# A change to a kernel

A Trainium2 kernel in Tile for eight cores. Each change is traced through the code before it is run; then its result is given, and at the end why.

## The inputs

From the reference program:

~~~python
D_MODEL = 1024
BATCH = 1
SEQ = 512
DEPTH = 2
CHUNK = 64
Q_BLOCK = 128
N_MIXERS = 2
N_CONV_LAYERS = (DEPTH + 1) // 2
N_ATTN_LAYERS = DEPTH // 2
CONV_WIDTH = 31
N_HEADS = 8
HEAD_DIM = D_MODEL // N_HEADS // 2
V_DIM = 2 * HEAD_DIM
N_GROUPS = 4
EXPERTS_PER_GROUP = 8
N_EXPERTS = N_GROUPS * EXPERTS_PER_GROUP
TOP_K = 2
D_EXPERT = D_MODEL // 2
ROW_BLOCK = 256
EPS = 1e-6
kernel_name = "hybrid_conv_diffattn_hmoe"
_drawn_inputs = setup_float32
def setup_float32(seed: int = 0) -> dict:
    key = jax.random.key(0)
    ks = iter(jax.random.split(key, 32))
    f32 = jnp.float32
    def nrm(shape, scale):
        return jax.random.normal(next(ks), shape, f32) * scale
    def gain(shape):
        return 1.0 + nrm(shape, 0.02)
    D, NC, NA = D_MODEL, N_CONV_LAYERS, N_ATTN_LAYERS
    return {
        "x": nrm((BATCH, SEQ, D), 1.0),
        "norm1_g": gain((DEPTH, D)),
        "norm2_g": gain((DEPTH, D)),
        "conv_w_in": nrm((NC, D, 2 * D), D ** -0.5),
        "conv_b_in": nrm((NC, 2 * D), 0.02),
        "conv_dw": nrm((NC, CONV_WIDTH, D), CONV_WIDTH ** -0.5),
        "conv_dw_b": nrm((NC, D), 0.02),
        "conv_ln_g": gain((NC, D)),
        "conv_ln_b": nrm((NC, D), 0.02),
        "conv_w_out": nrm((NC, D, D), D ** -0.5),
        "conv_b_out": nrm((NC, D), 0.02),
        "attn_w_qkv": nrm((NA, D, 3 * D), D ** -0.5),
        "attn_q_g": gain((NA, HEAD_DIM)),
        "attn_k_g": gain((NA, HEAD_DIM)),
        "attn_lq1": nrm((NA, HEAD_DIM), 0.1),
        "attn_lk1": nrm((NA, HEAD_DIM), 0.1),
        "attn_lq2": nrm((NA, HEAD_DIM), 0.1),
        "attn_lk2": nrm((NA, HEAD_DIM), 0.1),
        "attn_subln_g": gain((NA, V_DIM)),
        "attn_w_o": nrm((NA, D, D), D ** -0.5),
        "moe_w_grp": nrm((DEPTH, D, N_GROUPS), D ** -0.5),
        "moe_b_grp": nrm((DEPTH, N_GROUPS), 0.01),
        "moe_w_exp": nrm((DEPTH, D, N_EXPERTS), D ** -0.5),
        "moe_b_exp": nrm((DEPTH, N_EXPERTS), 0.01),
        "moe_w1": nrm((DEPTH, N_EXPERTS, D, D_EXPERT), D ** -0.5),
        "moe_w3": nrm((DEPTH, N_EXPERTS, D, D_EXPERT), D ** -0.5),
        "moe_w2": nrm((DEPTH, N_EXPERTS, D_EXPERT, D), D_EXPERT ** -0.5),
    }
def setup_float32(seed=0):
    import zlib
    import numpy as np
    out = dict(_drawn_inputs(seed))
    spreads = {}
    factors = {'attn_q_g': 4.045,
     'attn_k_g': 3.078,
     'attn_lq1': 5.234,
     'attn_subln_g': 2.832,
     'moe_b_grp': 8.0,
     'moe_b_exp': 3.95}
    for name, (base, spread) in spreads.items():
        noise = np.random.default_rng([zlib.crc32(name.encode()), seed]).standard_normal(out[name].shape)
        drawn = base * np.exp(spread * noise) if base else spread * noise
        out[name] = __import__('jax').numpy.asarray(drawn.astype(out[name].dtype))
    for name, factor in factors.items():
        out[name] = (out[name] * factor).astype(out[name].dtype)
    return out
def setup_inputs():
    return {k: jnp.asarray(v).astype(jnp.bfloat16) for k, v in setup_float32(0).items()}
~~~

## The kernel

This version passes the check below. Parts that the changes do not touch are left out, as marked.

~~~python
import math
import concourse.bass as bass
import concourse.tile as tile
from concourse import mybir
from concourse.kernels.custom_comms.mesh import (
    tile_mesh_allgather_device,
    tile_mesh_alltoall_device,
)
F32 = mybir.dt.float32
BF = mybir.dt.bfloat16
FH = mybir.dt.float16
I32 = mybir.dt.int32
AF = mybir.ActivationFunctionType
OP = mybir.AluOpType
AX = mybir.AxisListType
E8 = ("core_a", "core_b", "hbm")
GROUPS = [list(range(8))]
EPS = 1e-6
LAM_INIT = 0.8 - 0.6 * math.exp(-0.3)
ENGINES = [getattr(mybir.EngineType, n) for n in ("Pool", "Activation", "PE", "DVE", "SP")]
CW = 31
NDVE = 7
CAP = 64
D = 1024
K8 = 8
def input_shard_spec():
    return {
        "moe_w1": (None, E8, None, None),
        "moe_w3": (None, E8, None, None),
        "moe_w2": (None, E8, None, None),
        "conv_dw": (None, None, E8),
        "conv_dw_b": (None, E8),
    }
SET_EXP = "natural_log_exp_and_others"
SET_SILU = "silu_and_others"
SET_SIG = "sigmoid_and_others"
class Act:
    def __init__(self, tc):
        self.tc, self.nc = tc, tc.nc
        self.since, self.pre = [], None
    def _order(self, a, b):
        self.tc.add_manual_dep(
            a.ins,
            b.ins.name,
            mybir.DependencyInfo(mybir.DependencyClass.NoSync, mybir.DependencyReason.DATA),
            reason="activation table",
        )
    def table(self, name):
        i = self.nc.scalar.preload_act_table_set(name)
        for p in self.since + ([self.pre] if self.pre is not None else []):
            self._order(i, p)
        self.since, self.pre = [], i
    def fence(self):
        self.since, self.pre = [], None
    def _add(self, i):
        if self.pre is not None:
            self._order(i, self.pre)
        self.since.append(i)
        return i
    def activation(self, *a, **k):
        return self._add(self.nc.scalar.activation(*a, **k))
    def copy(self, *a, **k):
        return self._add(self.nc.scalar.copy(*a, **k))
class Kern:
    def __init__(self, tc, ins, outs):
        self.tc, self.nc, self.ins, self.out = tc, tc.nc, ins, outs[0]
        self.act = Act(tc)
        self.wq = []
    def ps(self, shape, dt=F32, name="p"):
        return self.psA.tile(shape, dt, tag="p", name=name)
    def pss(self, shape, dt=F32, name="s"):
        return self.psB.tile(shape, dt, tag="s", bufs=1, name=name)
    def rstd(self, out, ss, n):
        nc = self.nc
        lt = self.tmp.tile(list(out.shape), F32, tag="lnt%d" % out.free_size(), name="lnt")
        self.act.activation(lt[:], ss, AF.Ln, bias=self.eps[: out.shape[0], :], scale=1.0 / n)
        self.act.activation(out, lt[:], AF.Exp, scale=-0.5)
    def warm(self, src, n, after=None):
        for i in range(n):
            m = self.nc.tensor.matmul(self.wps[:, 0 : src.free_size()], self.ones128[:], src, start=True, stop=True)
            if after is not None:
                self.order(m, after)
    def order(self, a, b):
        self.tc.add_manual_dep(
            a.ins,
            b.ins.name,
            mybir.DependencyInfo(mybir.DependencyClass.NoSync, mybir.DependencyReason.DATA),
            reason="order",
        )
    def build(self):
        tc, nc, ins = self.tc, self.nc, self.ins
        from contextlib import ExitStack
        with ExitStack() as st:
            P = lambda name, bufs: st.enter_context(tc.sbuf_pool(name=name, bufs=bufs))
# ... lines 95 to 100 left out
            self.wps = self.psB.tile([128, 512], F32, tag="warm", name="wps")
# ... lines 102 to 106 left out
    def setup(self):
        tc, nc, ins = self.tc, self.nc, self.ins
        c = self.const
        scr = self.wpool.tile([128, 12288], BF, tag="w", name="scr")
# ... lines 111 to 113 left out
        sa = self.big.tile([128, 4096], BF, tag="a8", bufs=1, name="sa")
        sb = self.big.tile([128, 4096], BF, tag="b8", bufs=1, name="sb")
# ... lines 116 to 122 left out
        self.junk = self.big.tile([128, 2, D], BF, tag="xg", name="junk")
        for t in range(4):
            nc.sync.dma_start(out=self.x_all[:, t, :], in_=ins["x"][0, t * 128 : (t + 1) * 128, :])
        pid = nc.sync.partition_id()
        self.pid = pid
        def ident(dt, name):
            t = c.tile([128, 128], dt, name=name)
            nc.gpsimd.memset(t[:], 1.0)
            nc.gpsimd.affine_select(
                out=t[:], in_=t[:], compare_op=OP.is_equal, fill=0.0, base=0, pattern=[[-1, 128]], channel_multiplier=1
            )
            return t
        self.ones128 = c.tile([128, 128], BF, name="ones128")
        nc.vector.memset(self.ones128[:], 1.0 / 128)
        self.zero = c.tile([128, 512], BF, name="zero")
# ... lines 138 to 140 left out
        rows = self.rows = c.tile([128, 128], BF, name="rows")
        rowb = self.rowb = c.tile([128, 128], BF, name="rowb")
        nc.vector.memset(rows[:], 0.0)
        nc.vector.memset(rowb[:], 0.0)
        r = lambda ap: ap.rearrange("(k p) -> k p", p=128)
        g = nc.gpsimd
        a = nc.scalar
        a.dma_start(out=rows[0:8, :], in_=r(ins["norm1_g"][0, :]))
        a.dma_start(out=rows[26:57, :], in_=ins["conv_dw"][0, :, :])
        a.dma_start(out=rows[57:58, :], in_=ins["conv_dw_b"][0:1, :])
        nc.sync.dma_start(out=rowb[24:25, :], in_=ins["conv_b_in"][0:1, bass.ds(pid * 128, 128)])
        nc.sync.dma_start(out=rowb[25:26, :], in_=ins["conv_b_in"][0:1, bass.ds(pid * 128 + 1024, 128)])
        self.id_f = ident(F32, "id_f")
        g.dma_start(out=rowb[8:16, :], in_=r(ins["conv_ln_g"][0, :]))
        g.dma_start(out=rowb[16:24, :], in_=r(ins["conv_ln_b"][0, :]))
        for i in range(2):
            g.dma_start(out=rowb[58:59, i * 64 : i * 64 + 64], in_=ins["attn_q_g"][0:1, :])
            g.dma_start(out=rowb[59:60, i * 64 : i * 64 + 64], in_=ins["attn_k_g"][0:1, :])
        g.dma_start(out=rowb[60:61, :], in_=ins["attn_subln_g"][0:1, :])
        for l in range(2):
            g.dma_start(out=rowb[64 + 8 * l : 72 + 8 * l, :], in_=r(ins["norm2_g"][l, :]))
        self.w_in = self.big.tile([128, K8, 256], BF, tag="Y", name="w_in")
        wv = ins["conv_w_in"][0].rearrange("(k p) n -> p k n", p=128)
        pida = nc.scalar.partition_id()
        nc.scalar.dma_start(out=self.w_in[:, :, 128:256], in_=wv[:, :, bass.ds(pida * 128 + 1024, 128)])
        nc.scalar.dma_start(out=self.w_in[:, :, 0:128], in_=wv[:, :, bass.ds(pida * 128, 128)])
        self.xo = c.tile([128, 512], BF, name="xo")
        for h in range(2):
            nc.sync.dma_start(
                out=self.xo[h * 64 : h * 64 + 64, :],
                in_=ins["x"][0, bass.ds(pid * 64, 64), h * 512 : h * 512 + 512],
            )
        self.w_out = self.big.tile([128, K8, D], BF, tag="wo", name="w_out")
        for k in range(K8):
            self.wload(self.w_out[:, k, :], ins["conv_w_out"][0, k * 128 : k * 128 + 128, :])
        def bc(vec, name, dma=nc.gpsimd.dma_start):
            t = c.tile([128, 512], BF, name=name)
            for h in range(2):
                dma(
                    out=t[h * 64 : h * 64 + 64, :],
                    in_=vec[:, h * 512 : h * 512 + 512].to_broadcast([64, 512]),
                )
            return t
        self.b_out = bc(ins["conv_b_out"][0:1, :], "b_out")
        self.g2 = [bc(ins["norm2_g"][0:1, :], "g2_0"), None]
        self.wr, self.br = [None, None], [None, None]
        def router(l, dma=nc.gpsimd.dma_start):
            w = self.tmp.tile([128, K8, 64], BF, tag=("hTo", "sqq")[l], bufs=l + 1, name="wr%d" % l)[:, :, 0:36]
            dma(out=w[:, :, 0:4], in_=ins["moe_w_grp"][l].rearrange("(k p) n -> p k n", p=128))
            dma(out=w[:, :, 4:36], in_=ins["moe_w_exp"][l].rearrange("(k p) n -> p k n", p=128))
            b = c.tile([128, 36], BF, name="br%d" % l)
            dma(out=b[:, 0:4], in_=ins["moe_b_grp"][l : l + 1, :].to_broadcast([128, 4]))
            dma(out=b[:, 4:36], in_=ins["moe_b_exp"][l : l + 1, :].to_broadcast([128, 32]))
            self.br[l] = b
            self.wr[l] = w
        router(0)
        def late(after):
            def dma(**k):
                i = nc.gpsimd.dma_start(**k)
                tc.add_manual_dep(
                    i.ins,
                    after.ins.name,
                    mybir.DependencyInfo(mybir.DependencyClass.Sync, mybir.DependencyReason.DATA),
                    reason="quiet time",
                )
            self.g1 = bc(ins["norm1_g"][1:2, :], "g1", dma)
            self.lv = c.tile([128, 4, 64], BF, name="lv")
            for i, n in enumerate(["attn_lq1", "attn_lk1", "attn_lq2", "attn_lk2"]):
                dma(out=self.lv[:, i, :], in_=ins[n][0:1, :].to_broadcast([128, 64]))
            router(1, dma)
            self.g2[1] = bc(ins["norm2_g"][1:2, :], "g2_1", dma)
            self.router_gain(1)
        self.late = late
        self.wqkv = c.tile([128, K8, 384], BF, name="wqkv")
        self.eps = c.tile([128, 1], F32, name="eps")
        nc.vector.memset(self.eps[:], EPS)
        self.mean_w = c.tile([128, 128], BF, name="mean_w")
        nc.vector.memset(self.mean_w[:], 1.0 / 1024)
        self.id_h = ident(FH, "id_h")
        self.ones_f = c.tile([128, 128], F32, name="ones_f")
        nc.vector.memset(self.ones_f[:], 1.0)
        self.msq_w = c.tile([128, 128], BF, name="msq_w")
        nc.vector.memset(self.msq_w[:], 0.25)
        self.pair = c.tile([128, 128], F32, name="pair")
        idf = self.id_f
        nc.vector.tensor_copy(self.pair[:], idf[:])
        nc.vector.tensor_copy(self.pair[0:64, 64:128], idf[0:64, 0:64])
        nc.vector.tensor_copy(self.pair[64:128, 0:64], idf[64:128, 64:128])
        self.E = c.tile([128, 64], BF, name="E")
        for p0 in (0, 64):
            nc.vector.tensor_copy(self.E[p0 : p0 + 64, :], idf[p0 : p0 + 64, p0 : p0 + 64])
        self.U = c.tile([128, 128], BF, name="U")
        self.ones0 = c.tile([128, 128], BF, name="ones0")
        nc.gpsimd.memset(self.U[:], 1.0)
        for h in range(2):
            s = self.U[:, h * 64 : h * 64 + 64]
            nc.gpsimd.affine_select(
                out=s, in_=s, compare_op=OP.is_ge, fill=0.0, base=-1, pattern=[[1, 64]], channel_multiplier=-1
            )
        nc.vector.memset(self.ones0[0:64, :], 1.0)
        nc.vector.memset(self.ones0[64:128, :], 0.0)
        self.blk64 = c.tile([128, 128], BF, name="blk64")
        nc.vector.memset(self.blk64[:], 0.0)
        for i in range(2):
            nc.vector.memset(self.blk64[i * 64 : i * 64 + 64, i * 64 : i * 64 + 64], 1.0 / 64)
        self.iota1 = c.tile([128, CAP], FH, name="iota1")
        nc.gpsimd.iota(self.iota1[:], [[1, CAP]], base=1, channel_multiplier=0, allow_small_or_imprecise_dtypes=True)
        self.mL = c.tile([128, 128], BF, name="mL")
        self.mR = c.tile([128, 64], BF, name="mR")
        nc.gpsimd.memset(self.mL[:], 0.0)
        for c0 in range(2):
            nc.gpsimd.memset(self.mL[c0 * 64 : c0 * 64 + 1, 0:64], 1.0)
        nc.gpsimd.memset(self.mR[:], -1e30)
    def wload(self, out, in_, after=None):
        i = self.nc.sync.dma_start(out=out, in_=in_)
        if after is not None:
            self.tc.add_manual_dep(
                i.ins,
                after.ins.name,
                mybir.DependencyInfo(mybir.DependencyClass.Sync, mybir.DependencyReason.DATA),
                reason="exchange first",
            )
        elif len(self.wq) >= 4:
            self.tc.add_manual_dep(
                i.ins,
                self.wq[-4].ins.name,
                mybir.DependencyInfo(mybir.DependencyClass.Sync, mybir.DependencyReason.DATA),
                reason="weights in flight",
            )
        self.wq.append(i)
    def load_experts(self, l):
        ins = self.ins
        res = []
        for e in range(4):
            w = self.wpool.tile([128, 12288], BF, tag="w", name="w%d%d" % (l, e))
# ... lines 276 to 279 left out
        def chunks():
            for e in range(4):
                for wt, n, step in zip(res[e], ("moe_w1", "moe_w3", "moe_w2"), (2, 2, 1)):
                    src = ins[n][l, e].rearrange("(k p) f -> p k f", p=128)
                    for k in range(0, wt.shape[1], step):
                        after = yield
                        self.wload(wt[:, k : k + step, :], src[:, k : k + step, :], after)
# ... lines 287 to 289 left out
    def issue(self, it, n, after=None):
        left = 4
        for _ in range(n):
            try:
                it.send(after)
            except StopIteration:
                return
            left -= 1
            if left == 0:
                after = None
    def conv(self):
        tc, nc, ins = self.tc, self.nc, self.ins
        c, tmp = self.const, self.tmp
        self.act.table(SET_EXP)
        xT = self.xT
        for t in range(4):
            tp = self.ps([128, 8, 128], BF, name="tpx")
            for k in range(K8):
                nc.tensor.transpose(tp[:, k, :], self.x_all[:, t, k * 128 : k * 128 + 128], self.id_bf[:])
            nc.vector.tensor_copy(xT[:, :, t * 128 : t * 128 + 128], tp[:])
        tp = self.pss([128, 128], BF, name="tp")
        lastt = nc.tensor.transpose(tp[:], self.rows[:], self.id_bf[:])
        cols = self.cols = c.tile([128, 128], F32, name="cols")
# ... lines 313 to 319 left out
        NPE = CW - NDVE
        tap2 = c.tile([128, 2, NPE, 2], BF, name="tap2")
        nc.vector.tensor_copy(tap2[:], tq[:, :, 26 + NDVE : 26 + CW].unsqueeze(3).to_broadcast([128, 2, NPE, 2]))
        whi, wlo = self.wg[:, 0], self.wg[:, 1]
        for k in range(K8):
            self.whi_last = self.act.activation(
                whi[:, k, :], self.w_in[:, k, :], AF.Copy, scale=self.c_g1[:, k : k + 1]
# ... lines 327 to 330 left out
        ss = c.tile([128, 4], F32, name="ssx")
        rs = c.tile([128, 4], F32, name="rsx")
        for t in range(4):
            i = self.act.activation(self.junk[:, t % 2, :], self.x_all[:, t, :], AF.Square, accum_out=ss[:, t : t + 1])
            if t == 3:
                self.order(i, self.whi_last)
        self.rstd(rs[:], ss[:], D)
        pa = self.ps([128, 512], name="pa")
        pg = self.ps([128, 512], name="pg")
        mains = ((pg, slice(128, 256)), (pa, slice(0, 128)))
        for p, cs in mains:
            for k in range(K8):
                if p is pg and k == 6:
                    prs = self.ps([128, 512], name="prs")
                    rr4 = tmp.tile([128, 4, 128], F32, tag="f512", bufs=4, name="rr4")
# ... lines 346 to 355 left out
        self.dg = self.big.tile([128, 2 * NPE, 64], BF, tag="pp", name="dg")
# ... lines 357 to 361 left out
        )
        self.order(dgi, lastw)
        tp = self.pss([128, 128], BF, name="tpb")
        nc.tensor.transpose(tp[:], self.rowb[:], self.id_bf[:])
        colb = c.tile([128, 128], F32, name="colb")
# ... lines 367 to 369 left out
        self.qg = c.tile([128, 1], F32, name="qg")
        nc.vector.tensor_scalar(self.qg[:], colb[:, 58:59], 0.125, None, op0=OP.mult)
        self.kg = colb[:, 59:60]
        self.sg = c.tile([128, 1], F32, name="sg")
        nc.vector.tensor_scalar(self.sg[:], colb[:, 60:61], 1.0 - LAM_INIT, None, op0=OP.mult)
        rsb = tmp.tile([128, 512], F32, tag="f512", bufs=4, name="rsb")
        self.act.copy(rsb[:], prs[:])
        self.act.table(SET_SIG)
        self.warm(self.zero[:], 7, lastp)
        gv = tmp.tile([128, 512], F32, tag="f512", bufs=4, name="gv")
        av = tmp.tile([128, 512], F32, tag="f512", bufs=4, name="av")
        sg = tmp.tile([128, 512], F32, tag="f512", bufs=4, name="sg")
        self.W0, self.it0 = self.load_experts(0)
        self.issue(self.it0, 14)
        PAD = CW - 1
        u32 = self.u32
        uA, uB = self.uhi, self.ulo
        for u in (u32, uA, uB):
            nc.vector.memset(u[:, 0:PAD], 0.0)
        for q in range(2):
            sl = slice(q * 256, q * 256 + 256)
            su = slice(PAD + q * 256, PAD + q * 256 + 256)
            nc.vector.tensor_tensor(gv[:, sl], pg[:, sl], rsb[:, sl], op=OP.mult)
            self.act.activation(sg[:, sl], gv[:, sl], AF.Sigmoid, bias=colb[:, 25:26])
        for q in range(2):
            sl = slice(q * 256, q * 256 + 256)
            su = slice(PAD + q * 256, PAD + q * 256 + 256)
            nc.vector.tensor_tensor(av[:, sl], pa[:, sl], rsb[:, sl], op=OP.mult)
            nc.vector.scalar_tensor_tensor(
                u32[:, su], av[:, sl], colb[:, 24:25], sg[:, sl], op0=OP.add, op1=OP.mult
            )
            lo, hi = slice(0, 64), slice(64, 128)
            self.act.copy(uA[lo, su], u32[lo, su])
            self.act.copy(uB[hi, su], u32[hi, su])
            nc.vector.tensor_tensor(uA[hi, su], u32[lo, su], uA[lo, su], op=OP.subtract)
            lastb = nc.gpsimd.tensor_tensor(uB[lo, su], u32[hi, su], uB[hi, su], op=OP.subtract)
        self.colb = colb
        self.order(self.router_gain(0), lastb)
        acc = tmp.tile([128, 512], F32, tag="f512", bufs=4, name="acc")
        nc.vector.tensor_scalar(
            acc[:], u32[:, 0:512], self.cols[:, 26:27], self.cols[:, 57:58], op0=OP.mult, op1=OP.add
        )
        for j in range(1, NDVE):
            self.last_tap = nc.vector.scalar_tensor_tensor(
                acc[:], u32[:, j : j + 512], self.cols[:, 26 + j : 27 + j], acc[:], op0=OP.mult, op1=OP.add
            )
        vs, vr = self.vs, self.vr
        for ch in range(2):
            pc = self.ps([128, 256], name="pc%d" % ch)
            for j in range(NDVE, CW):
                for hh, u in enumerate((uA, uB)):
                    nc.tensor.matmul(
                        pc[hh * 64 : hh * 64 + 64, :],
                        self.dg[:, hh * NPE + j - NDVE, :],
                        u[:, j + ch * 256 : j + ch * 256 + 256],
                        start=j == NDVE,
                        stop=j == CW - 1,
                        skip_group_check=True,
                    )
            cs = slice(ch * 256, ch * 256 + 256)
            nc.vector.tensor_tensor(vs[:].rearrange("p s t -> p (s t)")[:, cs], pc[:], acc[:, cs], op=OP.add)
        tile_mesh_alltoall_device(tc, vr[:], vs[:], replica_groups=GROUPS)
        self.act.table(SET_EXP)
        vh, sq = self.vh, self.sq
        i = nc.vector.tensor_copy(vh[:], vr[:])
        self.issue(self.it0, 13, i)
        self.act.activation(sq[:], vr[:], AF.Square, scale=1.0 / 16)
        pm = self.pss([128, 64], name="pm")
        pq = self.ps([128, 64], name="pq")
        for k in range(8):
# ... lines 440 to 443 left out
        mean = tmp.tile([128, 64], F32, tag="mean", bufs=1, name="mean")
        nm2 = tmp.tile([128, 64], F32, tag="nm2", bufs=1, name="nm2")
        var = tmp.tile([128, 64], F32, tag="var", bufs=1, name="var")
        rl = tmp.tile([128, 64], F32, tag="rl", bufs=1, name="rl")
        nc.vector.tensor_copy(mean[:], pm[:])
        nc.vector.scalar_tensor_tensor(nm2[:], mean[:], -1.0, mean[:], op0=OP.mult, op1=OP.mult)
        nc.vector.tensor_tensor(var[:], pq[:], nm2[:], op=OP.add)
        lt = tmp.tile([128, 64], F32, tag="lt64", bufs=1, name="lt64")
        lv = nc.vector.tensor_scalar(var[:], var[:], 0.0, EPS, op0=OP.max, op1=OP.add)
        self.act.activation(lt[:], var[:], AF.Ln)
        self.act.activation(rl[:], lt[:], AF.Exp, scale=-0.5)
        self.act.table(SET_SILU)
        z = tmp.tile([128, 8, 64], F32, tag="f512", bufs=4, name="z")
        zi = nc.vector.tensor_tensor(z[:], vr[:], mean[:].unsqueeze(1).to_broadcast([128, 8, 64]), op=OP.subtract)
        self.order(zi, lv)
        s32 = tmp.tile([128, 8, 64], F32, tag="f512", bufs=4, name="s32")
        shi, slo = self.shi, self.slo
        py = self.ps([128, 512], name="py")
        for k in range(8):
            nc.vector.scalar_tensor_tensor(
                z[:, k, :], z[:, k, :], self.c_lng[:, k : k + 1], rl[:], op0=OP.mult, op1=OP.mult
            )
            self.act.activation(s32[:, k, :], z[:, k, :], AF.Silu, bias=self.c_lnb[:, k : k + 1])
        for k in range(0, 8, 2):
            sl = slice(k, k + 2)
            nc.vector.tensor_copy(shi[:, sl, :], s32[:, sl, :])
            nc.vector.tensor_tensor(slo[:, sl, :], s32[:, sl, :], shi[:, sl, :], op=OP.subtract)
        self.act.table(SET_EXP)
        self.proj(py, [shi, slo], self.w_out)
        xb = tmp.tile([128, 512], F32, tag="f512", bufs=4, name="xb")
        nc.gpsimd.tensor_tensor(xb[:], self.xo[:], self.b_out[:], op=OP.add)
        self.xr = c.tile([128, 512], F32, name="xr")
        for i in range(2):
            cs = slice(i * 256, i * 256 + 256)
            nc.vector.tensor_tensor(self.xr[:, cs], py[:, cs], xb[:, cs], op=OP.add)
    def router_gain(self, l):
        w = self.const.tile([128, K8, 36], F32, name="wrg%d" % l)
        i = self.nc.gpsimd.tensor_tensor(
            w[:],
            self.wr[l],
            self.colb[:, 64 + 8 * l : 72 + 8 * l].unsqueeze(2).to_broadcast([128, K8, 36]),
            op=OP.mult,
        )
        self.wr[l] = w
        return i
    def proj(self, py, parts, w):
        nc = self.nc
        n, first = len(parts), None
        for k in range(8):
            for i, s in enumerate(parts):
                for h in range(2):
                    m = nc.tensor.matmul(
                        py[h * 64 : h * 64 + 64, :],
                        s[:, k, :],
                        w[:, k, h * 512 : h * 512 + 512],
                        start=k == 0 and i == 0,
                        stop=k == 7 and i == n - 1,
                        skip_group_check=True,
                    )
                    first = first or m
        return first
    def norm_own(self, g, name):
        nc, tmp = self.nc, self.tmp
        ss = tmp.tile([128, 2], F32, tag="ss1", name="ss1")
        junk = tmp.tile([128, 512], BF, tag="junk5", bufs=1, name="junk5")
        pt = self.pss([128, 1], name="pt")
        for i in range(2):
            cs = slice(i * 256, i * 256 + 256)
            self.act.activation(junk[:, cs], self.xr[:, cs], AF.Square, accum_out=ss[:, i : i + 1])
        for i in range(2):
            nc.tensor.matmul(pt[:], self.pair[:], ss[:, i : i + 1], start=i == 0, stop=i == 1)
        rs = tmp.tile([128, 1], F32, tag="rs1", name="rs1")
        self.rstd(rs[:], pt[:], D)
        h = tmp.tile([128, 512], FH, tag="hown", bufs=1, name=name)
        def half(i):
            cs = slice(i * 256, i * 256 + 256)
            return nc.vector.scalar_tensor_tensor(h[:, cs], self.xr[:, cs], rs[:], g[:, cs], op0=OP.mult, op1=OP.mult)
        return h, rs, half
    def logits(self, l):
        nc, tmp = self.nc, self.tmp
        pl = self.ps([128, 36], name="pl")
        hd = tmp.tile([128, 8, 64], F32, tag="hd", bufs=1, name="hd")
        for j2 in range(2):
# ... lines 527 to 530 left out
            for d in range(2):
                ot, it = hd[:, d * 4 + j2 * 2 : d * 4 + j2 * 2 + 2, :], tp[:, :, d * 64 : d * 64 + 64]
                nc.vector.tensor_copy(ot, it)
        ks = (0, 1, 4, 5, 2, 3, 6, 7)
        for k in ks:
            for d in range(2):
                nc.tensor.matmul(
                    pl[d * 64 : d * 64 + 64, :],
                    hd[:, k, :],
                    self.wr[l][:, k, :],
                    start=k == ks[0],
                    stop=k == ks[-1],
# ... lines 543 to 545 left out
    def route(self, l, pl, rs):
        nc, tmp = self.nc, self.tmp
        T = lambda n, w=1: tmp.tile([128, w], F32, tag=n, name=n, bufs=1)
# ... lines 549 to 582 left out
    def onehot(self, pos2, n, name, tag="pp"):
        nc = self.nc
        P = (self.big if tag == "pp" else self.tmp).tile([128, n, CAP], FH, tag=tag, name="P" + name)
        step = n // 2
        for i in range(0, n, step):
            self.last_eq = nc.vector.tensor_tensor(
                P[:, i : i + step, :].rearrange("p n (a b) -> p n a b", b=2),
                pos2[:, i : i + step, :].unsqueeze(2).to_broadcast([128, step, CAP // 2, 2]),
                self.iota1[:].rearrange("p (a b) -> p a b", b=2).unsqueeze(1).to_broadcast([128, step, CAP // 2, 2]),
                op=OP.is_equal,
            )
        return P
    def moe(self, l):
        tc, nc, ins = self.tc, self.nc, self.ins
        c, tmp = self.const, self.tmp
# ... lines 598 to 603 left out
        hall = self.big.tile([128, 8, 512], FH, tag="a8", bufs=1, name="hall")
        def send(i):
            cs = slice(i * 256, i * 256 + 256)
            tile_mesh_allgather_device(
                tc, hall[:, :, cs], h[:, cs], "R p f -> S p R f", replica_groups=GROUPS, stream="hall%d" % i
            )
# ... lines 610 to 613 left out
        gr = tmp.tile([128, 8, 4], F32, tag="gr", bufs=1, name="gr")
        tile_mesh_alltoall_device(tc, gr[:], gates[:].rearrange("p (s e) -> p s e", s=8), replica_groups=GROUPS, stream="gates")
        self.order(half(1), self.last_gate)
        send(1)
        self.act.table(SET_SILU)
        m = tmp.tile([128, 8, 4], BF, tag="m", bufs=1, name="m")
# ... lines 620 to 627 left out
        posm = tmp.tile([128, 32], F32, tag="posm", bufs=1, name="posm")
        pos2 = tmp.tile([128, 32, 2], FH, tag="pos2", bufs=1, name="pos2")
# ... lines 630 to 633 left out
        P = self.onehot(pos2, 32, "m")
        gate = self.last_eq
        grh = tmp.tile([64, 8, 4], FH, tag="grh", bufs=1, name="grh")
        nc.vector.tensor_copy(grh[:], gr[0:64, :, :])
        pn = self.pss([128, 4], name="pn")
        for r in range(8):
            nc.tensor.matmul(pn[:], self.ones0[:], m[:, r, :], start=r == 0, stop=r == 7)
        cf = tmp.tile([1, 12], F32, tag="cf", bufs=1, name="cf")
        ci = tmp.tile([1, 5], I32, tag="ci", bufs=1, name="ci")
        cmpj = tmp.tile([1, 4, 7], F32, tag="cmpj", bufs=1, name="cmpj")
        thr = self.thr
        nc.vector.tensor_tensor(
            cmpj[:], pn[0:1, :].unsqueeze(2).to_broadcast([1, 4, 7]), thr[:].unsqueeze(1).to_broadcast([1, 4, 7]), op=OP.is_gt
        )
        nc.vector.reduce_sum(cf[:, 0:4], cmpj[:], axis=AX.X)
        nc.vector.reduce_sum(cf[:, 5:6], cf[:, 0:4], axis=AX.X)
        nc.vector.tensor_scalar(cf[:, 6:7], cf[:, 5:6], 1.0, 5.0, op0=OP.is_gt, op1=OP.mult)
        nc.vector.scalar_tensor_tensor(
            cf[:, 8:12], cf[:, 0:4], 1.0, self.iota1[0:1, 0:4], op0=OP.mult, op1=OP.mult, accum_out=cf[:, 7:8]
        )
        nc.vector.tensor_scalar(cf[:, 4:5], cf[:, 7:8], cf[:, 6:7], 5.0, op0=OP.max, op1=OP.min)
        nc.vector.tensor_copy(ci[:], cf[:, 0:5])
        P4 = P[:].rearrange("p (r e) c -> p r (e c)", e=4)
        xg = self.big.tile([128, 8, 4, CAP], FH, tag="xg", name="xg")
        self.gather(hall, P4, 4, xg)
        if l == 0:
            wq = ins["attn_w_qkv"][0].rearrange("(k p) n -> p k n", p=128)
            for a in range(3):
                self.wload(
                    self.wqkv[:, :, a * 128 : a * 128 + 128],
                    wq[:, :, bass.ds(self.pid * 128 + a * 1024, 128)],
                    after=gate if a == 0 else None,
                )
            self.w_o = self.big.tile([128, K8, D], BF, tag="wo", name="w_o")
            for k in range(K8):
                self.wload(self.w_o[:, k, :], ins["attn_w_o"][0, k * 128 : k * 128 + 128, :])
        GT = self.big.tile([128, 2, 8, 64], FH, tag="GT", name="GT")
        gsl = tmp.tile([128, 2], F32, tag="gsl", bufs=1, name="gsl")
        Y = self.big.tile([128, 2, D], BF, tag="Y", name="Y")
        part = self.big.tile([128, 8, 512], BF, tag="b8", bufs=1, name="part")
        def enter(ep):
            return [self.ffn_in(W[e], lambda k, e=e: xg[:, k, e, :]) for e in (2 * ep, 2 * ep + 1)]
        def leave(ep, hid):
            pair = lambda r: P4[0:64, r, ep * 128 : ep * 128 + 128]
            tp = self.ps([128, 8, 64], FH, name="tpg")
            gps = self.pss([128, 4], name="gps")
            for r in range(8):
                nc.tensor.transpose(tp[:, r, :], pair(r), self.id_h[0:64, 0:64])
                nc.tensor.matmul(
                    gps[:], pair(r), grh[:, r, :], start=r == 0, stop=r == 7, skip_group_check=True
                )
            nc.vector.tensor_copy(GT[:, ep, :, :], tp[:])
            for i in range(2):
                sl = slice(i * 64, i * 64 + 64)
                nc.vector.tensor_copy(gsl[sl, ep : ep + 1], gps[sl, 2 * ep + i : 2 * ep + i + 1])
            yp = [self.ps([128, 512], name="yp%d" % h2) for h2 in range(2)]
            for f in range(4):
                for h2 in range(2):
                    for i in range(2):
                        nc.tensor.matmul(
                            yp[h2][i * 64 : i * 64 + 64, :],
                            hid[i][:, f, :],
                            W[2 * ep + i][2][:, f, h2 * 512 : h2 * 512 + 512],
                            start=f == 0,
                            stop=f == 3,
                            skip_group_check=True,
                        )
            g1 = gsl[:, ep : ep + 1]
            nc.vector.tensor_scalar(Y[:, ep, 0:512], yp[0][:], g1, None, op0=OP.mult)
            self.act.activation(Y[:, ep, 512:1024], yp[1][:], AF.Copy, scale=g1)
        leave(0, enter(0))
        case = nc.values_load(ci[0:1, 4:5], min_val=0, max_val=5)
        self.act.fence()
        for arm in tc.Switch(case, 6):
            hid = enter(1)
            extra = None
            if 1 <= arm <= 4:
                xr = self.extra_in(W, arm - 1, posm, hall)
            leave(1, hid)
            if 1 <= arm <= 4:
                extra = self.extra_out(W, arm - 1, grh, *xr)
            self.combine(GT, Y, extra, part)
            if arm == 5:
                for e in range(4):
                    nv = nc.values_load(ci[0:1, e : e + 1], min_val=0, max_val=7)
                    with tc.For_i(0, nv, 1) as _:
                        extra = self.extra_out(W, e, grh, *self.extra_in(W, e, posm, hall))
                        self.combine(None, None, extra, part)
        self.act.fence()
        if l == 0:
            one = tmp.tile([1, 1], F32, tag="one", bufs=1, name="one")
            self.quiet = self.act.copy(one[:], part[0:1, 0, 0:1])
            self.act.table(SET_EXP)
        recv = self.big.tile([128, 8, 512], BF, tag="a8", bufs=1, name="recv")
        nh = 2
        w = 512 // nh
        for c0 in range(nh):
            cs = slice(c0 * w, c0 * w + w)
            tile_mesh_alltoall_device(
                tc, recv[:, :, cs], part[:, :, cs], replica_groups=GROUPS, stream="sum%d" % c0
            )
        if l == 0:
            self.late(self.quiet)
        for c0 in range(nh):
            cs = slice(c0 * w, c0 * w + w)
            if l == 1:
                for q in range(2):
                    pr = self.ps([128, 128], name="pr")
                    for r in range(8):
                        m = nc.tensor.matmul(
                            pr[:],
                            self.id_bf[:],
                            recv[:, r, c0 * w + q * 128 : c0 * w + q * 128 + 128],
                            start=r == 0,
                            stop=r == 7,
                        )
                        if r == 0 and c0 + q:
                            self.order(m, last)
                    last = m
                    self.finish(2 * c0 + q, pr[:])
                continue
            pr = self.ps([128, w], name="pr")
            for r in range(8):
                nc.tensor.matmul(pr[:], self.id_bf[:], recv[:, r, cs], start=r == 0, stop=r == 7)
            if l == 0:
                i = nc.vector.tensor_tensor(self.xr[:, cs], self.xr[:, cs], pr[:], op=OP.add)
                if c0 == 1:
                    self.W1, self.it1 = self.load_experts(1)
                    self.issue(self.it1, 3, i)
                    self.warm(recv[:, 7, :], 2)
    def gather(self, hall, P, ne, xg):
        nc = self.nc
        n = ne * CAP
        for j in range(4):
            pgs = [self.ps([128, n], name="pgt%d" % h2) for h2 in range(2)]
# ... lines 769 to 778 left out
            nc.vector.tensor_copy(xg[:, j, :, :].rearrange("p e c -> p (e c)"), pgs[0][:])
            self.act.copy(xg[:, 4 + j, :, :].rearrange("p e c -> p (e c)"), pgs[1][:])
    def ffn_in(self, We, xk):
        nc, tmp = self.nc, self.tmp
# ... lines 783 to 795 left out
        sl = tmp.tile([128, 4, CAP], F32, tag="sl", name="sl")
        self.act.activation(sl[:], pf[:, 0, :, :], AF.Silu)
        hid = tmp.tile([128, 4, CAP], BF, tag="hid", bufs=4, name="hid")
        nc.vector.tensor_tensor(hid[:], sl[:], pf[:, 1, :, :], op=OP.mult)
        return hid
    def extra_in(self, W, e, posm, hall):
        nc, tmp = self.nc, self.tmp
        pe = posm[:].rearrange("p (r e) -> p r e", e=4)[:, :, e]
        nc.vector.tensor_scalar(pe, pe, -float(CAP), None, op0=OP.add)
        pos2 = tmp.tile([128, 8, 2], FH, tag="posx", bufs=1, name="posx")
        nc.vector.tensor_copy(pos2[:], pe.unsqueeze(2).to_broadcast([128, 8, 2]))
        P = self.onehot(pos2, 8, "x", "p0")
        xg = tmp.tile([128, 8, 1, CAP], FH, tag="p1", name="xgx")
        self.gather(hall, P, 1, xg)
        hid = self.ffn_in(W[e], lambda k: xg[:, k, 0, :])
        return P, hid
    def extra_out(self, W, e, grh, P, hid):
        nc, tmp = self.nc, self.tmp
        GT = tmp.tile([128, 8, 64], FH, tag="aT", name="GTx")
# ... lines 815 to 824 left out
        g1 = tmp.tile([128, 1], F32, tag="gslx", bufs=1, name="gslx")
        nc.vector.tensor_copy(g1[:], gps[:])
        Y = tmp.tile([128, 512], BF, tag="sqq", name="Yx")
# ... lines 828 to 840 left out
        return GT, Y
    def combine(self, GT, Y, extra, part):
        nc = self.nc
        ops = []
# ... lines 845 to 850 left out
        for s in range(8):
            po = self.ps([128, 512], name="po")
            for i, (g, y) in enumerate(ops):
                st = dict(start=i == 0, stop=i == len(ops) - 1, skip_group_check=True)
                if g is None:
                    nc.tensor.matmul(po[:], self.id_bf[:], part[:, s, :], **st)
                    continue
                for h2 in range(2):
# ... lines 859 to 864 left out
            if s in (1, 3, 6, 7):
                self.act.copy(part[:, s, :], po[:])
            else:
                nc.vector.tensor_copy(part[:, s, :], po[:])
    def attn(self):
        tc, nc, ins = self.tc, self.nc, self.ins
        c, tmp = self.const, self.tmp
        T = lambda n, w=1: tmp.tile([128, w], F32, tag=n, name=n)
        lp = tmp.tile([128, 64], F32, tag="lp", name="lp")
        ls = T("ls", 2)
        for i in range(2):
            i2 = nc.vector.scalar_tensor_tensor(
                lp[:], self.lv[:, 2 * i, :], 1.0, self.lv[:, 2 * i + 1, :], op0=OP.mult, op1=OP.mult, accum_out=ls[:, i : i + 1]
            )
            self.order(i2, self.last_tap)
        le = T("le", 2)
        self.act.activation(le[:], ls[:], AF.Exp)
# ... lines 882 to 885 left out
        hT = tmp.tile([128, 4, 128], FH, tag="hTo", bufs=1, name="hTo")
        hTa = self.big.tile([128, 8, 4, 2, 64], FH, tag="a8", bufs=1, name="hTa")
# ... lines 888 to 904 left out
        qT = c.tile([128, 512], FH, name="qT")
        kT = c.tile([128, 512], FH, name="kT")
        v = c.tile([128, 4, 128], FH, name="v")
        pk = self.ps([128, 512], name="pk")
        pq = self.ps([128, 512], name="pq")
        sk = tmp.tile([128, 512], BF, tag="sqq", name="sk")
        sq = tmp.tile([128, 512], BF, tag="sqq", name="sq")
        pv = self.ps([128, 4, 128], name="pv")
        early, late = (0, 1, 4, 5), (2, 3, 6, 7)
        def mm(p, a, k):
            return nc.tensor.matmul(
                p[:],
                self.wqkv[:, k, a * 128 : a * 128 + 128],
                hTa[:, :, k % 4, k // 4, :],
                start=k == 0,
                stop=k == 7,
                skip_group_check=True,
            )
        def values(t):
            for k in range(8):
                for i in range(2):
                    m = nc.tensor.matmul(
                        pv[i * 64 : i * 64 + 64, t, :],
                        hTa[:, 2 * t + i, k % 4, k // 4, :],
                        self.wqkv[:, k, 256:384],
                        start=k == 0,
                        stop=k == 7,
                        skip_group_check=True,
                    )
            return m
        def norm(p, sqs, dst, g, cs, after=None):
            n = cs.stop - cs.start
            pss = self.ps([128, n], name="pssq")
            m = nc.tensor.matmul(pss[:], self.blk64[:], sqs[:, cs], start=True, stop=True)
            if after is not None:
                self.order(m, after)
            rq = tmp.tile([128, n], F32, tag="f512", bufs=4, name="rq")
            self.act.activation(rq[:], pss[:], AF.Ln, bias=self.eps[:])
            self.act.activation(rq[:], rq[:], AF.Exp, scale=-0.5)
            nc.vector.scalar_tensor_tensor(dst[:, cs], p[:, cs], g, rq[:], op0=OP.mult, op1=OP.mult)
        firsts = []
        for ks in (early, late):
            for p, a in ((pk, 1), (pq, 0)):
                for k in ks:
# ... lines 949 to 963 left out
        osend = self.big.tile([128, 8, 64], FH, tag="os", name="osend")
        def scores(b):
            n = 128 * (b + 1)
            pr = []
            for cc in range(2):
                sl = slice(cc * 64, cc * 64 + 64)
                psc = self.ps([128, n], name="psc%d" % cc)
                nc.tensor.matmul(
                    psc[:], qT[sl, b * 128 : b * 128 + 128], kT[sl, 0:n], start=True, stop=False, skip_group_check=True
                )
                nc.tensor.matmul(
                    psc[:, n - 64 : n], self.mL[sl, :], self.mR[sl, :], start=False, stop=True, skip_group_check=True
                )
                nm = T("anm%d" % cc)
                nc.vector.reduce_max(nm[:], psc[:], axis=AX.X, negate=True)
                p = tmp.tile([128, 512], FH, tag="p%d" % cc, name="p%d" % cc)
                rsum = T("rsum%d" % cc)
                self.act.activation(p[:, 0:n], psc[:], AF.Exp, bias=nm[:], accum_out=rsum[:])
                pr.append((p, rsum))
            return pr
        def mix(b, pr):
            dws = []
            for cc, (p, rsum) in enumerate(pr):
                w = T("w%d" % cc)
                nc.vector.reciprocal(w[:], rsum[:])
                dw = tmp.tile([128, 128], FH, tag="dw%d" % cc, name="dw%d" % cc)
# ... lines 990 to 992 left out
                    nc.vector.tensor_scalar(dw[:], self.id_h[:], w[:], nlam[:], op0=OP.mult, op1=OP.mult)
                dws.append(dw)
            ta = self.ps([128, 4, 128], name="ta")
            for i in range(b + 1):
                for cc in range(2):
                    nc.tensor.matmul(
                        ta[:, i, :],
                        pr[cc][0][:, i * 128 : i * 128 + 128],
                        dws[cc][:],
                        start=cc == 0,
                        stop=cc == 1,
                        skip_group_check=True,
                    )
            aT = tmp.tile([128, 4, 128], FH, tag="aT", name="aT")
            h = (b + 1) // 2
            if h:
                nc.vector.tensor_copy(aT[:, 0:h, :], ta[:, 0:h, :])
            self.act.copy(aT[:, h : b + 1, :], ta[:, h : b + 1, :])
            return aT
        def av(b, aT):
            po = self.ps([128, 128], name="poa")
            for i in range(b + 1):
                nc.tensor.matmul(po[:], v[:, i, :], aT[:, i, :], start=i == 0, stop=i == b)
            return po
        def subln(b, po):
            so = tmp.tile([128, 128], BF, tag="so", name="so")
            self.act.activation(so[:], po[:], AF.Square)
            pso = self.pss([128, 128], name="pso")
            nc.tensor.matmul(pso[:], self.ones128[:], so[:], start=True, stop=True)
            ro = tmp.tile([128, 128], F32, tag="ro", name="ro")
            self.act.activation(ro[:], pso[:], AF.Ln, bias=self.eps[:])
            self.act.activation(ro[:], ro[:], AF.Exp, scale=-0.5)
            nc.vector.scalar_tensor_tensor(
                osend[:, 2 * b : 2 * b + 2, :].rearrange("p s t -> p (s t)"), po[:], self.sg[:], ro[:], op0=OP.mult, op1=OP.mult
            )
        s3 = scores(3)
        s2 = scores(2)
        nc.vector.tensor_copy(v[:], pv[:])
        a3 = mix(3, s3)
        s1 = scores(1)
        o3 = av(3, a3)
        a2 = mix(2, s2)
        s0 = scores(0)
        subln(3, o3)
        o2 = av(2, a2)
        a1 = mix(1, s1)
        subln(2, o2)
        o1 = av(1, a1)
        a0 = mix(0, s0)
        subln(1, o1)
        o0 = av(0, a0)
        subln(0, o0)
        orecv = self.big.tile([128, 8, 64], FH, tag="or", name="orecv")
        tile_mesh_alltoall_device(tc, orecv[:], osend[:], replica_groups=GROUPS)
        self.warm(osend[:].rearrange("p s t -> p (s t)"), 2)
        py = self.ps([128, 512], name="pyo")
        self.issue(self.it1, 6, self.proj(py, [orecv], self.w_o))
        for i in range(2):
            cs = slice(i * 256, i * 256 + 256)
            nc.vector.tensor_tensor(self.xr[:, cs], self.xr[:, cs], py[:, cs], op=OP.add)
    def finish(self, q, pr):
        tc, nc = self.tc, self.nc
        cs = slice(q * 128, q * 128 + 128)
        xo = self.tmp.tile([128, 128], BF, tag="xout", bufs=4, name="xout%d" % q)
        nc.vector.tensor_tensor(xo[:], self.xr[:, cs], pr, op=OP.add)
        if q == 0:
            self.xa = self.big.tile([128, 2, 8, 256], BF, tag="wo", name="xa")
        hs = slice(q // 2 * 256, q // 2 * 256 + 256)
        xa = self.xa[:, q // 2]
        tile_mesh_allgather_device(
            tc,
            xa[:, :, q % 2 * 128 : q % 2 * 128 + 128],
            xo[:],
            "R p f -> S p R f",
            replica_groups=GROUPS,
            stream="out%d" % q,
        )
        if q % 2:
            ov = self.out[0].rearrange("(r t) (h f) -> h t r f", t=64, h=2)
            for h in range(2):
                (nc.sync, nc.scalar)[h].dma_start(out=ov[h][:, :, hs], in_=xa[h * 64 : h * 64 + 64, :, :])
def kernel(tc: tile.TileContext, ins: dict, outs: list) -> None:
    nc = tc.nc
    k = Kern(tc, ins, outs)
    with tc.sbuf_pool(name="thr", bufs=1) as tp:
        k.thr = tp.tile([1, 7], F32, name="thr")
        nc.gpsimd.iota(k.thr[:], [[CAP, 7]], base=CAP, channel_multiplier=0, allow_small_or_imprecise_dtypes=True)
        k.build()
~~~

## The check

Each version is built for the chip and then run in the instruction-level simulator with its race detector on. The run must end, and the outputs must be finite and agree with the reference within bounds. A version can fail by a data race, a semaphore race, a deadlock, NaN or inf, wrong values, a read of memory that it has not written, or a refusal by the build. The simulator fills memory that was never written with NaN and refuses most reads of bytes that still belong to an earlier tile. Tile gives a tile its slot at its first write; tiles of one tag take their slots in the order in which the code first writes them, while other ready work may be reordered; a deadlock over slots is found when the kernel is built. The race detector takes semaphore waits and drains, with what follows from them, as order. Queue order serves between TensorE's matmuls and transposes, except in the row-tile case below; on another engine it does not order a compute instruction's write after an earlier compute instruction's read, whatever the distance. It also counts as data races, when nothing orders them, two engines on one PSUM bank and 32-partition quadrant, reads included; two matmuls from different row tiles of one tiling mode into one bank and quadrant; and two Pool instructions in which different Q7 cores both read or both write the same 16 partitions, the cores being counted from each operand's start partition. A wait on an engine's compute instruction covers its earlier compute instructions. Most reads of SBUF or PSUM bytes last written under another tensor's name are refused, padding included.

## Change 1, to the kernel above

~~~diff
--- before.py
+++ after.py
@@ -196,7 +196,7 @@
         router(0)
         def late(after):
             def dma(**k):
-                i = nc.gpsimd.dma_start(**k)
+                i = nc.sync.dma_start(**k)
                 tc.add_manual_dep(
                     i.ins,
                     after.ins.name,
@@ -209,7 +209,6 @@
                 dma(out=self.lv[:, i, :], in_=ins[n][0:1, :].to_broadcast([128, 64]))
             router(1, dma)
             self.g2[1] = bc(ins["norm2_g"][1:2, :], "g2_1", dma)
-            self.router_gain(1)
         self.late = late
         self.wqkv = c.tile([128, K8, 384], BF, name="wqkv")
         self.eps = c.tile([128, 1], F32, name="eps")
@@ -404,7 +403,7 @@
             nc.vector.tensor_tensor(uA[hi, su], u32[lo, su], uA[lo, su], op=OP.subtract)
             lastb = nc.gpsimd.tensor_tensor(uB[lo, su], u32[hi, su], uB[hi, su], op=OP.subtract)
         self.colb = colb
-        self.order(self.router_gain(0), lastb)
+        self.order(self.router_gain(0, nc.gpsimd), lastb)
         acc = tmp.tile([128, 512], F32, tag="f512", bufs=4, name="acc")
         nc.vector.tensor_scalar(
             acc[:], u32[:, 0:512], self.cols[:, 26:27], self.cols[:, 57:58], op0=OP.mult, op1=OP.add
@@ -476,9 +475,9 @@
         for i in range(2):
             cs = slice(i * 256, i * 256 + 256)
             nc.vector.tensor_tensor(self.xr[:, cs], py[:, cs], xb[:, cs], op=OP.add)
-    def router_gain(self, l):
+    def router_gain(self, l, eng):
         w = self.const.tile([128, K8, 36], F32, name="wrg%d" % l)
-        i = self.nc.gpsimd.tensor_tensor(
+        i = eng.tensor_tensor(
             w[:],
             self.wr[l],
             self.colb[:, 64 + 8 * l : 72 + 8 * l].unsqueeze(2).to_broadcast([128, K8, 36]),
@@ -667,6 +666,7 @@
             self.w_o = self.big.tile([128, K8, D], BF, tag="wo", name="w_o")
             for k in range(K8):
                 self.wload(self.w_o[:, k, :], ins["attn_w_o"][0, k * 128 : k * 128 + 128, :])
+            self.late(self.wq[-1])
         GT = self.big.tile([128, 2, 8, 64], FH, tag="GT", name="GT")
         gsl = tmp.tile([128, 2], F32, tag="gsl", bufs=1, name="gsl")
         Y = self.big.tile([128, 2, D], BF, tag="Y", name="Y")
@@ -722,7 +722,7 @@
         self.act.fence()
         if l == 0:
             one = tmp.tile([1, 1], F32, tag="one", bufs=1, name="one")
-            self.quiet = self.act.copy(one[:], part[0:1, 0, 0:1])
+            self.act.copy(one[:], part[0:1, 0, 0:1])
             self.act.table(SET_EXP)
         recv = self.big.tile([128, 8, 512], BF, tag="a8", bufs=1, name="recv")
         nh = 2
@@ -732,8 +732,6 @@
             tile_mesh_alltoall_device(
                 tc, recv[:, :, cs], part[:, :, cs], replica_groups=GROUPS, stream="sum%d" % c0
             )
-        if l == 0:
-            self.late(self.quiet)
         for c0 in range(nh):
             cs = slice(c0 * w, c0 * w + w)
             if l == 1:
@@ -1022,7 +1020,7 @@
             ro = tmp.tile([128, 128], F32, tag="ro", name="ro")
             self.act.activation(ro[:], pso[:], AF.Ln, bias=self.eps[:])
             self.act.activation(ro[:], ro[:], AF.Exp, scale=-0.5)
-            nc.vector.scalar_tensor_tensor(
+            self.last_o = nc.vector.scalar_tensor_tensor(
                 osend[:, 2 * b : 2 * b + 2, :].rearrange("p s t -> p (s t)"), po[:], self.sg[:], ro[:], op0=OP.mult, op1=OP.mult
             )
         s3 = scores(3)
@@ -1042,6 +1040,7 @@
         subln(1, o1)
         o0 = av(0, a0)
         subln(0, o0)
+        self.order(self.router_gain(1, nc.vector), self.last_o)
         orecv = self.big.tile([128, 8, 64], FH, tag="or", name="orecv")
         tile_mesh_alltoall_device(tc, orecv[:], osend[:], replica_groups=GROUPS)
         self.warm(osend[:].rearrange("p s t -> p (s t)"), 2)
~~~

### Trace

1. The hunks, in order.
 - `late.dma` issues from `nc.sync` instead of `nc.gpsimd`. It writes `g1`, `lv`, `br1` and `g2_1` (const) and `wr1` (tmp tag "sqq").
 - `self.router_gain(1)` leaves `late`.
 - The layer 0 call becomes `router_gain(0, nc.gpsimd)`.
 - `router_gain` takes an engine; it writes `wrg%d`, F32 [128, 8, 36].
 - `self.late(self.wq[-1])` is called in `moe(0)` after the `w_o` loads.
 - `self.quiet` is no longer stored; the copy into `one` stays.
 - The old `late` call after the "sum" exchanges goes.
 - `subln` stores `self.last_o`.
 - `router_gain(1, nc.vector)` runs after `subln(0, o0)`, ordered after `last_o`.

2. Is each late DMA legal from SP? The sources are inputs made bfloat16 by `setup_inputs`, and `g1`, `lv`, `wr1`, `br1` and `g2_1` are BF, so nothing casts. The Trainium skill (DMA page) ties cast and accumulate to the GpSimd path; neither occurs here. A broadcast source may repeat, and each destination names its elements once. On descriptors, `w[:, :, 0:4]` has 128 × 8 = 1024 runs and `w[:, :, 4:36]` another 1024. Even if one engine took them all, that is far below 65,535. All destinations are SBUF, so the issue path holds.

3. Does the manual dependency point backwards? `self.wq[-1]` at the call is the load of `w_o[:, 7, :]`, already appended by `wload`. Each late DMA gets a Sync edge from it. The `w_o` loads chain through `self.wq[-4]`, and the first `wqkv` load follows `gate`. None of these waits on a late tile. The DMAs are traced before `values_load` and the Switch, as the `w_o` loads are. No cycle arises here.

4. Who writes the late tiles before their readers? `g1`: two DMAs, h = 0 and 1, cover partitions 0–63 and 64–127. `lv`: i = 0 to 3 fill all four 64-wide rows. `br1`: columns 0:4 and 4:36 cover 36. `g2_1` is like `g1`. `lv` is first read in `attn`, which needs layer 0's router and experts done; the other vectors serve the later norms and layer 1. `late` sets `self.g1`, `self.lv`, `self.wr[1]`, `self.br[1]` and `self.g2[1]` while `moe(0)` is traced. Tile tracks write before read, so the names and bytes are present.

5. Is the new Vector instruction legal? `eng.tensor_tensor` on `nc.vector` has output `wrg1` F32 in SBUF, in0 `wr1` BF [128, 8, 36], and in1 `colb[:, 72:80]` F32 broadcast to [128, 8, 36]. Both inputs start at partition 0, so the different-quadrant hang condition is not met, and PSUM is not touched. `colb` columns 72:80 come from `rowb[72:80]`, filled by `norm2_g[1]`; the transpose and evacuation are partly left out, but layer 0 uses the same tile's columns 64:72. `wr1` is sliced to 36 columns and both DMAs fill them; the padding 36:64 is not read. The layer 0 call still uses Pool and returns `i` to `order`.

6. Does the order after `last_o` make a cycle? Python calls `subln` in the order 3, 2, 1, 0, so `last_o` is the write `osend[:, 0:2, :]`. `router_gain(1)` waits for it and writes `wrg1`, needed only by `moe(1)`. The neighbouring `xr` additions do not read `wrg1`. The exchange of `osend` does not wait on it by data. That edge alone closes, but it lengthens the life of `wr1`, taken next.

7. Does the longer life of `wr1` jam tag "sqq"? The tag has two slots: `bufs=l + 1` is 2 for l = 1. First writes are now `wr1`, then `Yx` in the arms, then `sk`, then `sq`. Formerly `wr1` came after `Yx` and was freed by an immediate gain. Now it holds one 1024-byte slot from before the Switch until `router_gain(1)`, after all attention blocks.

8. In the Switch, arm 0 writes no `Yx`; arms 1 to 4 make one; arm 5 makes one per e = 0, 1, 2, 3, each consumed by `self.combine(None, None, extra, part)` before the next. One free slot serves the first, a middle and the last loop. Nothing there needs `wr1` released.

9. In `attn`, `sk` takes the second slot and `sq` needs a third place while `wr1` lives. `wr1` cannot free first: its reader follows `last_o`, which follows scores on `qT`, which is normalised through `sq`. So `sq` must wait for the release of `sk`. The visible reader is `nc.tensor.matmul(pss[:], self.blk64[:], sqs[:, cs], start=True, stop=True)`. With `sqs` = `sk`, it needs neither `sq` nor `qT`. Its result feeds `kT` only. If all key norms are traced before the first query norm, `sk` frees and `sq` proceeds.

10. What would make that a cycle? `pssq` shares tag "p" and `rq` shares "f512", first written in code order. A query norm traced before the last key norm would need `sq`, which needs `sk`'s last read, which would sit behind that query norm: a build deadlock. The calls to `norm` are in left-out lines. The printed loop `((pk, 1), (pq, 0))` takes keys first, which fits the harmless order but does not prove it. The question stays open, with no cycle shown by the printed lines.

11. What went with the removed block? `self.quiet` had no reader apart from the moved `late` call. Its copy still reads `part` and is recorded by `Act`, so the table load that follows remains ordered. The "sum" exchanges and their streams are unchanged. No semaphore is hand-counted in the moved code.

12. Is there a race between the DMA into `wr1` and its slot's later use? The gain reads `wr1` under Tile's wait on both DMAs, and a later owner of the slot must follow the release, which depends on that read. Queue distance is not used as order.

13. Weighing: issue engine, initialisation, operands and manual edges all close. The riskiest new access is the long-held `wr1` in a two-slot tag with `sk` and `sq`. The key-side norm matmul, which of that tag reads only `sk` and can free its slot, is the line that closes it if key norms come first. A build deadlock is the one substantial alternative, resting on unseen call order. The forecast is a narrow pass.

Verdict before the run: it passes the check (chance of passing: 54 in 100).

### Result

The version deadlocked.

~~~text
concourse.bass_interp.DeadlockException: Deadlock detected!
Tile recv_4473 (needed by I-4476, InstRemoteDMABroadcastHostgenTriggerAnt from custom_comms/mesh.py::135) is waiting for a slot of tag 'a8' of pool 'big' (bufs=1); all of that tag's slots are held by hall_690.
Tile Yx_1740 (needed by I-1139, BassTileSwitchBlock from kernel.py::707) is waiting for a slot of tag 'sqq' of pool 'tmp' (bufs=2); only 1 of that tag's slots is held (by wr1_933), but this control-flow block can't start until as many are free as its body uses.
If the tiles on a line above must be live at the same time, raise bufs= for their tag or give some of them another tag.
Core 0, ins I-4471, InstTensorCopy from kernel.py::63 deadlocked waiting for instruction I-3621, InstTensorCopy from kernel.py::866 to complete in instruction I-4471
Core 0, ins I-4471, InstTensorCopy from kernel.py::63 deadlocked waiting for instruction I-4163, InstTensorCopy from kernel.py::866 to complete in instruction I-4471
Core 0, ins I-4471, InstTensorCopy from kernel.py::63 de
~~~

## Trying a fix

The message, cut at its end, says that the Switch block I-1139 cannot start: tag "sqq" has two slots, `wr1_933` holds one, and the block needs as many free as its body uses, so one is too few. `self.late(self.wq[-1])` now writes `wr1` before the Switch, while its only reader, `router_gain(1, nc.vector)`, follows `last_o`, after the Switch. Step 8 held one free slot enough. `recv_4473` waiting for `hall_690` follows, since the arms read `hall`. A repair must keep `wr1` out of tags that the Switch or the attention blocks need. Tag "or" serves without a new tag: its printed tile `orecv` is traced after the gain and has the same 1024 bytes per partition. The other late tiles are in `const`.

~~~diff
--- before.py
+++ after.py
@@ -186,5 +186,8 @@
         self.wr, self.br = [None, None], [None, None]
         def router(l, dma=nc.gpsimd.dma_start):
-            w = self.tmp.tile([128, K8, 64], BF, tag=("hTo", "sqq")[l], bufs=l + 1, name="wr%d" % l)[:, :, 0:36]
+            if l == 0:
+                w = self.tmp.tile([128, K8, 64], BF, tag="hTo", bufs=1, name="wr0")[:, :, 0:36]
+            else:
+                w = self.big.tile([128, K8, 64], BF, tag="or", name="wr1")[:, :, 0:36]
             dma(out=w[:, :, 0:4], in_=ins["moe_w_grp"][l].rearrange("(k p) n -> p k n", p=128))
             dma(out=w[:, :, 4:36], in_=ins["moe_w_exp"][l].rearrange("(k p) n -> p k n", p=128))
~~~

With `wr1` in "or", both "sqq" slots are free at the Switch, and `sk` and `sq` have theirs in `attn`. The gain needs nothing from `orecv`, so `wr1` is released before that exchange needs its slot; the exchange may wait for the gain, but not the reverse. No space is added. The risks are an unseen user of "or" in left-out lines and a later fault that this deadlock hid; both look smaller than the chance of a pass. Chance of passing: 83 in 100.

The patched version passed the check.

The run confirms that with `wr1` out of "sqq" the version builds and passes; the patched version was not run on a chip. The patch cures the fault for the check and keeps the whole change. The sentence that a repair must keep `wr1` out of such tags was too strong: the message also offers a larger `bufs=` for the tag, which was not tried. The patch may add a wait: where "or" has one slot, `orecv` waits for the gain to read `wr1`. The pool's slot count and any other user of "or" are in no printed line, so the run does not isolate that wait.

## Why change 1 failed

The deciding rule comes from the message: where the tiles that hold a tag's slots are not used by the control-flow block itself, the block starts only when as many slots of that tag are free as its body uses. The message does not print how the builder counts the `Yx` tiles of the arms; that the block needs both slots follows from its not starting with one free. A tile that holds a slot which the block needs at entry, that the block does not use itself, and whose last reader cannot run before the block starts, therefore closes a cycle if no other slot of its tag can come free first.

The original kernel was protected because `late` ran after the Switch, with `self.router_gain(1)` inside it.

On a chip. The build stops while the instructions are being ordered, so no program exists and nothing reaches a chip.

The trace in hindsight. Step 8 went wrong: "One free slot serves the first, a middle and the last loop. Nothing there needs `wr1` released." It ran the arms as ordinary code that takes slots one by one. The Switch is scheduled as one unit and could not start before both slots of "sqq" were free.

Step 7 had set out both facts, the two slots and the long hold, correctly. Step 3, "No cycle arises here", checked only manual edges and passed over the slot. Step 13 then rested the chance of a build deadlock on "unseen call order", although the printed Switch, `extra_out` and the moved gain already make the cycle once the block must find both slots free. The key-side norm that it relied on lies behind the Switch and cannot close it.

Steps 9 and 10 looked for the jam later, at `sk` and `sq`, and left it open. The build names no such jam, and no run shows whether one would follow. The patched version has no `wr1` in "sqq", so that pressure is gone there too.

To carry over. When a change makes a tile hold a slot at the entry of a Switch or another control-flow block, compare the slots of its tag that are left free with those that the whole block claims. If too few are left, check whether the tile's last reader can run before the block starts; if it cannot, the block does not use the tile itself, and no other slot of its tag can come free first, the build deadlocks.
